# A change to a kernel

A Trainium2 kernel in raw Bass. Each change is traced through the code before it is run; then its result is given, and at the end why.

## The inputs

From the reference program:

~~~python
D_MODEL = 1024
BATCH = 1
SEQ = 512
DEPTH = 2
N_A = DEPTH // 2
N_B = DEPTH - N_A
POOL_WINDOWS = (2, 4, 8, 16)
POOL_GROUPS = len(POOL_WINDOWS)
GROUP_W = D_MODEL // POOL_GROUPS
MLA_HEADS = 8
QK_NOPE = 128
QK_ROPE = 64
V_HEAD = 128
Q_RANK = 768
KV_RANK = 256
ROPE_THETA = 10000.0
ATTN_SCALE = 1.0 / math.sqrt(QK_NOPE + QK_ROPE)
Q_BLOCK = 128
PEER_HEADS = 8
N_KEYS = 128
N_EXPERTS = N_KEYS * N_KEYS
PEER_TOPK = 16
PEER_DQ = 256
PEER_DHALF = PEER_DQ // 2
TOKEN_CHUNK = 128
PLE_DIM = 256
EPS = 1e-6
kernel_name = 'yoco_pool_mla_peer_ple_trunk'
_drawn_inputs = setup_inputs
def setup_inputs(seed: int = 0) -> dict:
    key = jax.random.key(seed)
    ks = jax.random.split(key, 24)
    f32 = jnp.float32
    def nrm(k, shape, fan_in):
        return jax.random.normal(k, shape, f32) * (fan_in ** -0.5)
    def gain(k, shape):
        return 1.0 + 0.02 * jax.random.normal(k, shape, f32)
    D = D_MODEL
    return {
        'x': jax.random.normal(ks[0], (BATCH, SEQ, D), f32),
        'p': jax.random.normal(ks[1], (DEPTH, BATCH, SEQ, PLE_DIM), f32),
        'positions': jax.random.randint(ks[2], (BATCH, 1), 0, 1024, jnp.int32) + jnp.arange(SEQ, dtype=jnp.int32)[None, :],
        'mix_norm': gain(ks[3], (DEPTH, D)),
        'ffn_norm': gain(ks[4], (DEPTH, D)),
        'pool_w': nrm(ks[5], (N_A, POOL_GROUPS, GROUP_W, GROUP_W), GROUP_W),
        'pool_scale': gain(ks[6], (N_A, D)),
        'kv_in_norm': gain(ks[7], (D,)),
        'w_dkv': nrm(ks[8], (D, KV_RANK + QK_ROPE), D),
        'kv_norm': gain(ks[9], (KV_RANK,)),
        'w_ukv': nrm(ks[10], (KV_RANK, MLA_HEADS * (QK_NOPE + V_HEAD)), KV_RANK),
        'w_dq': nrm(ks[11], (N_B, D, Q_RANK), D),
        'q_norm': gain(ks[12], (N_B, Q_RANK)),
        'w_uq': nrm(ks[13], (N_B, Q_RANK, MLA_HEADS * (QK_NOPE + QK_ROPE)), Q_RANK),
        'w_o': nrm(ks[14], (N_B, MLA_HEADS * V_HEAD, D), MLA_HEADS * V_HEAD),
        'peer_wq': nrm(ks[15], (DEPTH, D, PEER_HEADS * PEER_DQ), D),
        'peer_keys': nrm(ks[16], (DEPTH, PEER_HEADS, 2, N_KEYS, PEER_DHALF), PEER_DHALF),
        'peer_u': nrm(ks[17], (DEPTH, N_EXPERTS, D), D),
        'peer_v': nrm(ks[18], (DEPTH, N_EXPERTS, D), PEER_HEADS),
        'ple_norm': gain(ks[19], (DEPTH, D)),
        'ple_wg': nrm(ks[20], (DEPTH, D, D), D),
        'ple_wp': nrm(ks[21], (DEPTH, PLE_DIM, D), PLE_DIM),
        'final_norm': gain(ks[22], (D,)),
    }
def setup_inputs(seed=0):
    import zlib
    import numpy as np
    out = dict(_drawn_inputs(seed))
    spreads = {}
    factors = {'kv_in_norm': 8.0, 'kv_norm': 7.98, 'q_norm': 8.0, 'ple_norm': 7.437, 'final_norm': 2.819}
    for name, (base, spread) in spreads.items():
        noise = np.random.default_rng([zlib.crc32(name.encode()), seed]).standard_normal(out[name].shape)
        drawn = base * np.exp(spread * noise) if base else spread * noise
        out[name] = __import__('jax').numpy.asarray(drawn.astype(out[name].dtype))
    for name, factor in factors.items():
        out[name] = (out[name] * factor).astype(out[name].dtype)
    return out
~~~

## The kernel

This version passes the check below. Parts that the changes do not touch are left out, as marked.

~~~python
import numpy as np
import concourse.bass as bass
from concourse import mybir
from contextlib import ExitStack
F32 = mybir.dt.float32
BF16 = mybir.dt.bfloat16
I32 = mybir.dt.int32
U32 = mybir.dt.uint32
ALU = mybir.AluOpType
ACT = mybir.ActivationFunctionType
AX = mybir.AxisListType.X
P = 128
S, D, DEPTH = 512, 1024, 2
NC = S // P
DB = D // P
PAIRS = DEPTH * NC
WINDOWS = (2, 4, 8, 16)
GW = D // len(WINDOWS)
H, NOPE, ROPE, VH = 8, 128, 64, 128
HEAD_PAIRS = H // 2
HALF = ROPE // 2
QR, KVR = 768, 256
SCALE = 1.0 / float(np.sqrt(NOPE + ROPE))
PH, TOPK = 8, 16
KSEL = PH * TOPK
NEXP = P * P
PLE = 256
EPS = 1e-6
LOW = -3.0e38
RING = 2
EXTRA = 3
PIECE = 2048
GROUP = 2
SLOTS = 9
DIAGS = 7
GATHERS = PAIRS * KSEL
LATE = 12
NEAR = 3 * D // 2
RANKED = 2
# ... lines 40 to 45 stand in the diff
FULL_ROWS, SHORT = 4, 4
FULL = FULL_ROWS * TOPK
CANDS = FULL + (TOPK - FULL_ROWS) * SHORT
G_KV, G_MIX1, G_PLE, G_CKV, G_Q = 0, DB, 2 * DB, 4 * DB, 4 * DB + KVR // P
G_MIX0 = G_Q + QR // P
G_FFN0 = G_MIX0 + DB
G_WIDTH = G_FFN0 + DB
# ... lines 53 to 68 left out
PLACED = [
# ... lines 70 to 147 left out
def incs(stage, g0, n):
    second = 1 if n == 2 else 0
    return {
        "pool": dict(normed=n, t_filled=n, t_copied=n, x_ready=n, pooled=n - 1, b_copied=0 if g0 else 1),
        "fnorm": dict(normed=n, hp_ready=n, t_filled=n if g0 else 2, t_copied=n if g0 else 2, gain_spread=1),
        **{name: dict(idx_ready=1) for name in RANKS},
        "latent": dict(normed=2 * n, hat_ready=n, t_filled=n + 1, t_copied=n + 1, m_copied=1, b_copied=1),
        "keys": dict(m_copied=2, b_copied=2),
        "dq": dict(normed=n, m_copied=1, b_copied=1, t_filled=n, t_copied=n),
        "uq": dict(m_copied=1, b_copied=1),
        "uqp": dict(m_copied=1, b_copied=1, t_filled=n, t_copied=n),
        "heads": dict(m_copied=2),
        "wo": dict(x_ready=n),
        "residual": dict(x_ready=1),
        "enorm": dict(normed=n, hat_ready=n, t_filled=n, t_copied=n),
# ... lines 163 to 169 stand in the diff
    }.get(stage, {})
def totals():
    count, at = {}, {}
    for st in SCHEDULE:
        at[st[:2]] = dict(count)
        for name, n in incs(*st).items():
            count[name] = count.get(name, 0) + n
    return at, count
# ... lines 178 to 184 left out
def before(name, stage, g0):
    return AT[stage, g0].get(name, 0)
# ... lines 187 to 202 left out
def homes():
    found, turns, taken, loads, last_wq, last_in = [], [0, 0], {}, {}, 0, {}
    for (name, g0, i), n in PIECES.items():
# ... lines 206 to 224 left out
        if (name, g0, i) == ("w_o", PAIRS - 2, 3):
# ... lines 226 to 230 left out
def placed_parts(g):
    placed = [[] for _ in range(KSEL)]
    for name, g0, n, units in PLACED[g][0]:
        st = name, g0, n
        first = PARTS[st] - len(units)
        for i, unit in enumerate(units):
            placed[unit].append((st, first + i))
# ... lines 238 to 244 stand in the diff
def adds_on_dve(n):
    return DVE_DONE[n + 1]
def adds_on_pe(n):
    return n + 1 - DVE_DONE[n + 1]
def dots_and_adds():
    dots, adds, done, late = [], {}, 0, []
# ... lines 251 to 256 left out
    for n in range(GATHERS):
# ... lines 258 to 271 left out
def added_by(n):
    return ADDS[max(m for m in DVE_ADDED if m <= n)]
def run_between(stages, gather, close_pair=None):
    running, spread = {}, []
    def step():
        if spread:
            (stage, g0, n), part = spread[0]
            ended = next(running[stage, g0, n], "ended")
            if ended != STEP:
                assert part < PARTS[stage, g0, n] - 1 or ended == "ended", (stage, part)
                spread.clear()
# ... lines 283 to 287 left out
        stage, g0, n = st
# ... lines 289 to 309 left out
def trunk(nc, consts, pools, gcols, gains, positions, x, pT, uv, near, far, weights, keys, out):
    ctx = ExitStack()
    with ctx:
        def sb(name, shape, dt=F32):
            return ctx.enter_context(nc.sbuf_tensor(name, shape, dt))
        def sem(name):
            return ctx.enter_context(nc.semaphore(name))
        W2 = GROUP * P
        X = sb("X", [P, NC, D])
# ... lines 319 to 330 left out
        HP = sb("HP", [P, D])
        A = sb("A", [P, 2, D])
        TT = sb("TT", [P, DB, W2])
        TU = sb("TU", [P, DB, W2])
        SC = sb("SC", [P, PIECE])
# ... lines 336 to 342 left out
        slot = [sb(f"slot{i}", [P, 2 * D]) for i in range(SLOTS)]
        places = {"ring": ring, "slot": slot, "extra": extra, "KV": [KV[:, i * PIECE:(i + 1) * PIECE] for i in range(4)],
                  "KT": [KT[:, :, 2 * P:4 * P]]}
        diag = [sb(f"diag{i}", [P, P]) for i in range(DIAGS)]
# ... lines 347 to 350 left out
        gate = sb("gate", [P, RANKED, KSEL])
# ... lines 352 to 356 left out
        half_f = sb("half_f", [P, 2, KSEL])
        shifted = sb("shifted", [P, PH, TOPK])
        gsum = sb("gsum", [P, PH])
        grec = sb("grec", [P, PH])
        amax = sb("amax", [P, NC * H])
        nmax = sb("nmax", [P, NC * H])
        asum = sb("asum", [P, NC * H])
# ... lines 364 to 372 stand in the diff
        inv = cst[:, C_INV:C_INV + HALF]
        eps = cst[:, C_EPS:C_EPS + 1]
        def ps(name, width):
            return ctx.enter_context(nc.psum_tensor(name, [P, width], F32))
        acc = ps("acc", D)
        M = ps("M", D)
        T = ps("T", D)
        B = ps("B", D)
        MB = (M, B)
        blocks = "p (b t) -> p b t"
        sq_out = A[:, 1, D // 2:D].bitcast(BF16)
# ... lines 384 to 402 left out
        cst_loaded, cols_loaded = sem("cst_loaded"), sem("cols_loaded")
        rows_of_gains_loaded, scale_spread = sem("rows_of_gains_loaded"), sem("scale_spread")
        pools_loaded, positions_loaded, one_ready = sem("pools_loaded"), sem("positions_loaded"), sem("one_ready")
        zeros_ready, pe_warmed = sem("zeros_ready"), sem("pe_warmed")
        later_pools_loaded = sem("later_pools_loaded")
        half_pooled, half_ready = sem("half_pooled"), sem("half_ready")
        x_loaded = [sem(f"x_loaded{c}") for c in range(NC)]
        w_loaded = {"ring": [sem(f"ring_loaded{i}") for i in range(RING)],
                    "KV": [sem(f"kept_loaded{i}") for i in range(4)], "KT": [sem("held_loaded")],
                    "extra": [sem(f"extra_loaded{i}") for i in range(EXTRA)],
                    "slot": [sem(f"slot_loaded{i}") for i in range(SLOTS)]}
        keys_loaded = sem("keys_loaded")
        pt_loaded = sem("pt_loaded")
        gain_spread = sem("gain_spread")
        weights_used, last_embedded = sem("weights_used"), sem("last_embedded")
        normed = sem("normed")
        hat_ready, hp_ready, x_ready = sem("hat_ready"), sem("hp_ready"), sem("x_ready")
        t_filled = sem("t_filled")
        t_copied, m_copied, b_copied = sem("t_copied"), sem("m_copied"), sem("b_copied")
        squared, mixed, pooled = sem("squared"), sem("mixed"), sem("pooled")
        att_scored, att_maxed, att_exped = sem("att_scored"), sem("att_maxed"), sem("att_exped")
        att_normed, att_turned, att_copied, att_out = (sem("att_normed"), sem("att_turned"),
                                                       sem("att_copied"), sem("att_out"))
        gate_shifted, gate_exped = sem("gate_shifted"), sem("gate_exped")
        idx_ready, gate_ready = sem("idx_ready"), sem("gate_ready")
        rows_loaded = [sem(f"rows_loaded{i}") for i in range(SLOTS)]
        dotted_or_added, gelued, weighted = sem("dotted_or_added"), sem("gelued"), sem("weighted")
        diag_ready, pe_added = sem("diag_ready"), sem("pe_added")
        out_ready, out_stored = sem("out_ready"), sem("out_stored")
# ... lines 432 to 437 stand in the diff
        late_rows = ([extra[1 + i // 4][:, 512 * (i % 4):512 * (i % 4) + 512] for i in range(4 * (EXTRA - 1))] +
                     [SC[:, 512 * i:512 * i + 512] for i in range(4)])
        late_loaded = [sem(f"late_loaded{i}") for i in range(LATE)]
        def weight_of(n):
            late = n - (GATHERS - LATE)
            return best[:, 0, late:late + 1] if late >= 0 else w[:, n % SLOTS:n % SLOTS + 1]
        def used(name, g0, i):
            return PIECES[name, g0, i] + 1
        def norm_number(stage, g0, i=0):
            return before("normed", stage, g0) + i
        block = ctx.enter_context(nc.Block())
        @block.sync
        def _(sp):
            sp.dma_start(X[:, 0, :], x[0:P, :]).then_inc(x_loaded[0], 16)
# ... lines 452 to 456 left out
            for (name, g0, i), n in PIECES.items():
                if name == "ple_wp":
                    width, c = GROUP * P, g0 % NC
                    if groups:
                        sp.wait_ge(weights_used, last_wp)
                    if g0 < PAIRS - GROUP:
                        normed_by = "fnorm", g0 + GROUP
                        sp.wait_ge(t_filled, before("t_filled", *normed_by) + GROUP)
# ... lines 465 to 467 left out
                if had is not None and not there:
                    sp.wait_ge(weights_used, had + 1)
# ... lines 470 to 483 left out
                if n == FIRST_PIECES - 1:
                    sp.dma_start(KV[:, 4 * P:12 * P], pools[:, 4 * P:12 * P]).then_inc(later_pools_loaded, 16)
                    sp.dma_start(pos_i[:], positions).then_inc(positions_loaded, 16)
                    for c in range(1, NC):
                        sp.dma_start(X[:, c, :], x[c * P:(c + 1) * P, :]).then_inc(x_loaded[c], 16)
# ... lines 489 to 491 left out
        def _(pool):
            nc.gpsimd.memset(diag[0][:], 0.0).then_inc(zeros_ready, 1)
            nc.gpsimd.memset(rooted[:, :], 1.0).then_inc(one_ready, 1)
            for g in range(PAIRS):
                for k in range(KSEL):
                    if k in ranks_of(g):
                        pool.wait_ge(idx_ready, before("idx_ready", ranks_of(g)[k], g) + 1)
                    n, s = g * KSEL + k, (g * KSEL + k) % SLOTS
                    if n < SLOTS:
                        if s > FIRST_SLOT:
                            pool.wait_ge(weights_used, s - FIRST_SLOT + 2)
                    elif on_dve(n - SLOTS):
                        pool.wait_ge(dotted_or_added, ADDS[n - SLOTS])
                    else:
                        pool.wait_ge(pe_added, adds_on_pe(n - SLOTS))
                    width = 2 * D if n < GATHERS - LATE else NEAR
                    nc.gpsimd.indirect_dma_start(
                        out=slot[s][:, 0:width], out_offset=None, in_=uv[g // NC] if n < GATHERS - LATE else near,
                        in_offset=bass.IndirectOffsetOnAxis(ap=idx[:, g % RANKED, k:k + 1], axis=0),
# ... lines 511 to 517 stand in the diff
                    in_offset=bass.IndirectOffsetOnAxis(ap=idx[:, (PAIRS - 1) % RANKED, k:k + 1], axis=0),
                ).then_inc(late_loaded[i], 16)
        @block.tensor
        def _(pe):
            def piece(name, g0, i):
                where, h, loads, _, _ = HOMES[PIECES[name, g0, i]]
                pe.wait_ge(w_loaded[where][h], 16 * (loads + 1))
                return places[where][h]
            def transposes(src, n, width=P, at=0):
                for b in range(n):
                    last = nc.tensor.transpose(T[0:width, at + b * P:at + (b + 1) * P],
                                               src[:, b * width:(b + 1) * width], ident)
                return last
# ... lines 531 to 536 left out
            def products(g0, n, name, pieces, lhsT, kb, cols, at=lambda i: i * 256):
                for i in pieces:
# ... lines 539 to 543 left out
                    last.then_inc(weights_used, 1)
# ... lines 545 to 548 left out
            def warm(times, dst=acc, by=diag[0][:]):
                for _ in range(times):
                    last = nc.tensor.matmul(dst[:, 0:P], by, by, start=True, stop=True)
                return last
            def spread(dst, row, halves=(0, 1)):
                for half in halves:
                    at = ROWS + 2 * row + half
# ... lines 556 to 559 left out
            def gain_stage(g, n):
                pe.wait_ge(m_copied, before("m_copied", "gain", g))
                spread(M, 3).then_inc(gain_spread, 1)
                yield
            def renorm_stage(g, n):
                pe.wait_ge(t_copied, before("t_copied", "renorm", g))
                spread(T, 1 + g // NC).then_inc(gain_spread, 1)
                yield
                yield
                pe.wait_ge(hp_ready, before("hp_ready", "renorm", g) + 1)
            def pool_stage(g0, n):
# ... lines 571 to 577 left out
                for i in range(n):
# ... lines 579 to 592 left out
                    last.then_inc(t_filled, 1)
                    if g == 0:
                        warm(WARM_AGAIN).then_inc(pe_warmed, 1)
# ... lines 596 to 610 left out
                    last.then_inc(pooled if i < n - 1 else weights_used, 1)
            def fnorm_stage(g0, n):
                if g0 == 0:
                    yield
                    pe.wait_ge(t_copied, before("t_copied", "fnorm", 0))
                    for half in range(2):
                        pe.wait_ge((half_ready, x_ready)[half], 1)
                        transposes(X[:, 0, half * 512:half * 512 + 512], 4, at=half * 512).then_inc(t_filled, 1)
# ... lines 619 to 630 left out
            def asks_stage(half, g0, n):
                stage, width = f"asks{half}", n * P
                lo = place_of(g0) * P
# ... lines 634 to 650 left out
                def scores(p):
# ... lines 652 to 657 left out
                    for i in range(n):
                        for e in range(2):
                            at = (p % 2) * 512 + (2 * i + e) * P
# ... lines 661 to 673 left out
            def latent_stage(g0, n):
                t0 = before("t_copied", "latent", g0)
# ... lines 676 to 724 left out
            def uq_stage(g0, n):
                pe.wait_ge(t_copied, before("t_copied", "uq", g0))
                wait_mb("uq", g0)
                for q in range(4):
                    wp = piece("w_uq_nope", g0, q)
                    for e in range(2):
                        if e:
                            yield STEP
                        at = (2 * (q % 2) + e) * W2
# ... lines 734 to 737 left out
                    last.then_inc(weights_used, 1)
                    yield
            def uqp_stage(g0, n):
# ... lines 741 to 744 left out
                for i in range(n):
# ... lines 746 to 748 left out
                    transposes(qpe[i], H, ROPE).then_inc(t_filled, 1)
# ... lines 750 to 798 left out
            def enorm_stage(g0, n):
                for i in range(n):
# ... lines 801 to 803 left out
                    transposes(A[:, i, :], DB).then_inc(t_filled, 1)
            def gates_stage(g0, n):
                pe.wait_ge(t_copied, before("t_copied", "gates", g0))
                wait_mb("gates", g0, n)
                for i in range(4):
# ... lines 809 to 813 left out
                    last.then_inc(weights_used, 1)
                    yield
            def half_product(ch, i, wp):
                half, k0 = i // 2, 4 * (i % 2)
                for k in range(4):
                    last = nc.tensor.matmul(MB[ch][:, half * 512:half * 512 + 512],
                                            TT[:, k0 + k, ch * P:(ch + 1) * P], wp[:, k * 512:k * 512 + 512],
                                            start=(k0 + k == 0), stop=(k0 + k == DB - 1))
                return last
            def wp_stage(g0, n):
                pe.wait_ge(b_copied, before("b_copied", "wp", g0))
                wp = piece("ple_wp", g0 - 1, 0)
                for half in range(2):
                    if half:
                        yield STEP
                    last = product(B[:, half * 512:half * 512 + 512], pt, 1, wp[:, half * 1024:half * 1024 + 1024],
                                   2, 512)
                last.then_inc(last_embedded, 1)
                yield
# ... lines 833 to 846 stand in the diff
                wait_mb("add", g0, n)
                wp = piece("ple_wp", g0, 0)
                for i in range(n):
                    if i:
                        yield STEP
# ... lines 852 to 854 left out
                last.then_inc(weights_used, 1)
                yield
            stages = dict(pool=pool_stage, fnorm=fnorm_stage, asks0=lambda g, n: asks_stage(0, g, n),
# ... lines 858 to 860 left out
                          gain=gain_stage, renorm=renorm_stage)
            def gather(n):
                if on_dve(n):
                    return
                g, k = divmod(n, KSEL)
                mine = [m for m in range(g * KSEL, (g + 1) * KSEL) if not on_dve(m)]
                if n == mine[0] and g:
                    pe.wait_ge(x_ready, before("x_ready", "residual", g - 1) + 1)
                s = n % SLOTS
                pe.wait_ge(diag_ready, adds_on_pe(n))
                whole = [m for m in mine if m < GATHERS - LATE]
                for half in range(2 if n in whole else 1):
# ... lines 873 to 879 stand in the diff
                if n >= GATHERS - WARM_LAST:
                    warm(2, M, ident)
            run_between(stages, gather)
        @block.scalar
        def _(act):
            def norms(stage, g0, srcs, width, i=0):
                n = norm_number(stage, g0, i)
                for j, src in enumerate(srcs):
# ... lines 888 to 890 left out
                    nc.scalar.activation(sq_out[:, 0:width], src, ACT.Square, accum_out=ss[:, n + j:n + j + 1]
# ... lines 892 to 895 left out
                nc.scalar.activation(rms[:, n:n + len(srcs)], ss[:, n:n + len(srcs)], ACT.Sqrt, bias=eps,
                                     scale=1.0 / width).then_inc(normed, len(srcs))
            def rows(g0, n):
                return [X[:, (g0 + i) % NC, :] for i in range(n)]
            def pool_stage(g0, n):
# ... lines 901 to 903 left out
                if g0 == 0:
                    act.wait_ge(scale_spread, 1)
                    nc.scalar.activation(pool_scale, B[:, :], ACT.Copy).then_inc(b_copied, 1)
                yield
            def gain_stage(g, n):
                yield
                act.wait_ge(gain_spread, before("gain_spread", "gain", g) + 1)
                act.wait_ge(weights_used, used("wq", PAIRS - 2, 7))
                nc.scalar.activation(final_gain, M[:, :], ACT.Copy).then_inc(m_copied, 1)
            def fnorm_stage(g0, n):
# ... lines 914 to 918 left out
                for i in range(n):
                    yield
                    act.wait_ge(t_filled, before("t_filled", "fnorm", g0) + i + 1)
                    lo = place_of(g0 + i) * P
                    nc.scalar.activation(TT[:, :, lo:lo + P], T[:, :].rearrange(blocks, t=P), ACT.Copy
                                         ).then_inc(t_copied, 1)
            def asks_stage(half, g0, n):
                stage = f"asks{half}"
                for p in range(4):
                    yield
                    act.wait_ge(weights_used, used("wq", g0, 4 * half + p))
                    if p >= 2:
                        act.wait_ge(t_filled, before("t_filled", stage, g0) + p - 1)
                    nc.scalar.activation(asked[:, p % 2, :, 0:n * P],
                                         (B, M)[p % 2][:, :].rearrange("p (e t) -> p e t", e=2)[:, :, 0:n * P],
                                         ACT.Copy).then_inc((b_copied, m_copied)[p % 2], 1)
# ... lines 935 to 938 left out
            def rank_stage(name, g, n):
# ... lines 940 to 943 left out
                if g == 0:
                    r = norm_number("fnorm", 0)
                    act.wait_ge(hp_ready, 1)
# ... lines 947 to 950 left out
            def latent_stage(g0, n):
# ... lines 952 to 955 left out
                act.wait_ge(weights_used, used("w_dkv", g0, 0))
                yield from norms("latent", g0, [MB[i][:, 0:KVR] for i in range(n)], KVR, n)
            def keys_stage(g0, n):
                c = g0 % NC
                yield
                act.wait_ge(weights_used, used("w_ukv_k", g0, 0))
                for i in range(2):
                    nc.scalar.activation(KT[:, 4 * i:4 * i + 4, c * P:(c + 2) * P], MB[i][:, :].rearrange(blocks, t=W2),
                                         ACT.Copy).then_inc(copied[i], 1)
                yield
                act.wait_ge(weights_used, used("w_ukv_v", g0, 0))
                for i in range(n):
                    nc.scalar.activation(V[:, c + i, :], MB[i][:, :], ACT.Copy).then_inc(copied[i], 1)
            def dq_stage(g0, n):
                for _ in range(3):
                    yield
                act.wait_ge(weights_used, used("w_dq", g0, 2))
                yield from norms("dq", g0, [MB[i][:, 0:QR] for i in range(n)], QR)
            def uq_stage(g0, n):
                for half in range(2):
                    yield
                    yield
                    act.wait_ge(weights_used, used("w_uq_nope", g0, 2 * half + 1))
                    nc.scalar.activation(hat_of[g0][:, 4 * half:4 * half + 4, :], MB[half][:, :].rearrange(blocks, t=W2),
                                         ACT.Copy).then_inc(copied[half], 1)
            def uqp_stage(g0, n):
                for _ in range(3):
                    yield
                for i in range(n):
                    yield
                    act.wait_ge(t_filled, before("t_filled", "uqp", g0) + i + 1)
                    nc.scalar.activation(QPT[:, :, i * P:(i + 1) * P], T[0:ROPE, :].rearrange(blocks, t=P), ACT.Copy
                                         ).then_inc(t_copied, 1)
            def heads_stage(g, n):
# ... lines 990 to 992 left out
                at = (g % GROUP) * P
                def copy(k):
# ... lines 995 to 997 left out
                    nc.scalar.activation(probT[:, :, 0:width], T[:, :].rearrange("p (e s) -> p e s", e=2)[:, :, 0:width],
                                         ACT.Copy).then_inc(att_copied, 1)
                def exp(k):
                    act.wait_ge(att_maxed, pair0 + k + 1)
                    for e in range(2):
                        n = c * H + 2 * k + e
                        nc.scalar.activation(prob[:, k % 2, e, 0:width], B[:, e * 512:e * 512 + width], ACT.Exp,
                                             bias=nmax[:, n:n + 1], scale=SCALE, accum_out=asum[:, n:n + 1]
# ... lines 1006 to 1023 left out
            def gates_stage(g0, n):
                for _ in range(4):
                    yield
                act.wait_ge(weights_used, used("ple_wg", g0, 3))
                for i in range(n):
                    nc.scalar.activation(A[:, i, :], MB[i][:, :], ACT.Sigmoid).then_inc(copied[i], 1)
# ... lines 1030 to 1037 left out
                        c = (g0 + i) % NC
                        act.wait_ge(out_ready, c + 1)
                        act.dma_start(out[c * P:(c + 1) * P, :], outs[c]).then_inc(out_stored, 16)
            def tail_stage(g0, n):
                c = g0 % NC
                act.wait_ge(half_summed, 2)
# ... lines 1044 to 1063 stand in the diff
                yield
            stages = dict(pool=pool_stage, fnorm=fnorm_stage, asks0=lambda g, n: asks_stage(0, g, n),
                          asks1=lambda g, n: asks_stage(1, g, n), trig=trig_stage,
                          rank0=lambda g, n: rank_stage("rank0", g, n), rank1=lambda g, n: rank_stage("rank1", g, n),
                          rank_a=lambda g, n: rank_stage("rank_a", g, n), rank_b=lambda g, n: rank_stage("rank_b", g, n),
                          rank_c=lambda g, n: rank_stage("rank_c", g, n),
                          rank_d=lambda g, n: rank_stage("rank_d", g, n),
                          rank_e=lambda g, n: rank_stage("rank_e", g, n),
                          latent=latent_stage, keys=keys_stage, dq=dq_stage, uq=uq_stage, uqp=uqp_stage,
                          heads=heads_stage, enorm=enorm_stage, gates=gates_stage, add=add_stage, tail=tail_stage,
                          gain=gain_stage)
            def gather(n):
                g, k = divmod(n, KSEL)
# ... lines 1077 to 1082 stand in the diff
                nc.scalar.activation(weight_of(n), act_a[:, s:s + 1], ACT.Copy, scale=gate[:, g % RANKED, k:k + 1]
                                     ).then_inc(weighted, 1)
                if not on_dve(n):
                    if adds_on_pe(n) == DIAGS:
                        act.wait_ge(pe_warmed, 1)
                    act.wait_ge(weighted, n + 1)
                    if not slot_frees_diag(n) and adds_on_pe(n) > DIAGS:
                        act.wait_ge(pe_added, adds_on_pe(n) - DIAGS)
                    nc.scalar.activation(diag[adds_on_pe(n) % DIAGS][:], ident, ACT.Copy, scale=weight_of(n)
                                         ).then_inc(diag_ready, 1)
            act.wait_ge(one_ready, 1)
            nc.scalar.activation(rooted[:, :], rooted[:, :], ACT.Sqrt)
# ... lines 1095 to 1097 left out
        def _(dve):
            steps = [0]
            def step(ins):
                ins.then_inc(dve_steps, 1)
                steps[0] += 1
            def settle():
                dve.wait_ge(dve_steps, steps[0])
            def reciprocal_rms(stage, g0, i=0):
                n = norm_number(stage, g0, i)
                dve.wait_ge(normed, n + 1)
# ... lines 1108 to 1110 left out
            def columns(at, n):
                return gc[:, at:at + n].unsqueeze(2).broadcast_to([P, n, P])
            def pool_stage(g0, n):
                def mix(i):
                    g = g0 + i
                    r = reciprocal_rms("pool", g0, i)
                    if g >= 2:
                        dve.wait_ge(t_filled, before("t_filled", "pool", g0) + i)
                    nc.vector.tensor_scalar(hpool[:, g % 2, :], X[:, g, :], r, None, ALU.mult).then_inc(mixed, 1)
                def turned(i):
                    if g0 + i == 0:
                        dve.wait_ge(cols_loaded, 16)
                    dve.wait_ge(t_filled, before("t_filled", "pool", g0) + i + 1)
                    nc.vector.tensor_tensor(
                        TP.rearrange("p a (b t) -> p a b t", t=P), T[:, :].rearrange("p (a b t) -> p a b t", a=2, t=P),
                        gc[:, G_MIX0:G_MIX0 + DB].rearrange("p (a b) -> p a b", a=2).unsqueeze(3)
                        .broadcast_to([P, 2, DB // 2, P]), ALU.mult).then_inc(t_copied, 1)
                def product_done(i):
                    if i < n - 1:
                        dve.wait_ge(pooled, before("pooled", "pool", g0) + i + 1)
                    else:
                        dve.wait_ge(weights_used, used("pool_w", g0, 0))
                def add_first():
                    dve.wait_ge(b_copied, 1)
                    for half in range(2):
                        at = slice(half * 512, half * 512 + 512)
# ... lines 1137 to 1168 left out
            def fnorm_stage(g0, n):
                yield
                if g0 == 0:
                    for half in range(2):
                        dve.wait_ge(t_filled, before("t_filled", "fnorm", 0) + half + 1)
                        nc.vector.tensor_tensor(TT[:, 4 * half:4 * half + 4, 0:P],
                                                T[:, half * 512:half * 512 + 512].rearrange(blocks, t=P),
                                                columns(G_FFN0 + 4 * half, 4), ALU.mult).then_inc(t_copied, 1)
                for i in range(n):
# ... lines 1178 to 1183 left out
                    nc.vector.scalar_tensor_tensor(HN[i] if g else HP[:, :], X[:, g % NC, :], r, (M if g else acc)[:, :],
                                                   ALU.mult, ALU.mult).then_inc(hp_ready, 1)
# ... lines 1186 to 1329 left out
            def rope(dst, src, heads, c, tmp):
# ... lines 1331 to 1337 left out
                lo, hi = slice(0, HALF), slice(HALF, ROPE)
# ... lines 1339 to 1345 left out
            def latent_stage(g0, n):
                c, t0 = g0 % NC, before("t_filled", "latent", g0)
# ... lines 1348 to 1353 left out
                for i in range(n):
                    yield
                    dve.wait_ge(t_filled, t0 + i + 1)
                    at = slice(i * P, (i + 1) * P)
# ... lines 1358 to 1379 left out
            def dq_stage(g0, n):
                for _ in range(4):
                    yield
                for i in range(n):
# ... lines 1384 to 1386 left out
                    nc.vector.tensor_scalar(A[:, i, 0:QR], MB[i][:, 0:QR], r, None, ALU.mult).then_inc(copied[i], 1)
                nb = QR // P
                for i in range(n):
                    yield
                    dve.wait_ge(t_filled, before("t_filled", "dq", g0) + i + 1)
                    nc.vector.tensor_tensor(TT[:, 0:nb, i * P:(i + 1) * P], T[:, 0:QR].rearrange(blocks, t=P),
                                            columns(G_Q, nb), ALU.mult).then_inc(t_copied, 1)
            def uqp_stage(g0, n):
                yield
                yield
                dve.wait_ge(weights_used, used("w_uq_pe", g0, 1))
# ... lines 1398 to 1433 left out
            def wo_stage(g0, n):
                for _ in range(4):
                    yield
                dve.wait_ge(weights_used, used("w_o", g0, 3))
                for i in range(n):
                    c = (g0 + i) % NC
                    nc.vector.tensor_tensor(X[:, c, :], X[:, c, :], MB[i][:, :], ALU.add).then_inc(x_ready, 1)
                    if i < n - 1:
                        yield STEP
            def residual_stage(g, n):
                dve.wait_ge(pe_added, adds_on_pe((g + 1) * KSEL - 1))
                dve.wait_ge(dotted_or_added, added_by((g + 1) * KSEL - 1))
                nc.vector.tensor_tensor(X[:, g % NC, :], X[:, g % NC, :], acc[:, :], ALU.add).then_inc(x_ready, 1)
                yield
            def enorm_stage(g0, n):
                yield
                for i in range(n):
# ... lines 1451 to 1453 left out
                    nc.vector.tensor_scalar(A[:, i, :], X[:, (g0 + i) % NC, :], r, None, ALU.mult).then_inc(hat_ready, 1)
                for i in range(n):
                    yield
                    dve.wait_ge(t_filled, before("t_filled", "enorm", g0) + i + 1)
                    nc.vector.tensor_tensor(TT[:, :, i * P:(i + 1) * P], T[:, :].rearrange(blocks, t=P),
                                            columns(G_PLE + (g0 // NC) * DB, DB), ALU.mult).then_inc(t_copied, 1)
            def add_stage(g0, n):
                yield
                dve.wait_ge(weights_used, used("ple_wp", g0, 0))
                for i in range(n):
                    name = ("m_copied", "b_copied")[i]
                    dve.wait_ge(copied[i], before(name, "add", g0))
                    nc.vector.tensor_tensor(A[:, i, :], A[:, i, :], MB[i][:, :], ALU.mult).then_inc(copied[i], 1)
                    yield STEP
                for i in range(n):
                    c, name = (g0 + i) % NC, ("m_copied", "b_copied")[i]
                    dve.wait_ge(copied[i], before(name, "add", g0) + 1)
                    nc.vector.tensor_tensor(X[:, c, :], X[:, c, :], A[:, i, :], ALU.add).then_inc(x_ready, 1)
                    if i < n - 1:
                        yield STEP
                if g0 >= NC:
                    yield
                    yield
                    if g0 == NC:
                        dve.wait_ge(m_copied, before("m_copied", "gain", PAIRS - 1) + 1)
                    for i in range(n):
                        c = (g0 + i) % NC
                        r = reciprocal_rms("add", g0, i)
                        nc.vector.scalar_tensor_tensor(outs[c], X[:, c, :], r, final_gain, ALU.mult, ALU.mult
                                                       ).then_inc(out_ready, 1)
            def tail_stage(g0, n):
                c = g0 % NC
                halves = [slice(half * 512, half * 512 + 512) for half in range(2)]
                def add_far(i):
                    n = GATHERS - LATE + i
                    dve.wait_ge(late_loaded[i], 16)
                    dve.wait_ge(weighted, n + 1)
# ... lines 1491 to 1527 stand in the diff
                settle()
                for at in halves:
                    nc.vector.tensor_scalar(outs[c][:, at], outs[c][:, at], out_rstd[:, 0:1], None, ALU.mult
                                            ).then_inc(out_ready, 1)
                yield
            stages = dict(pool=pool_stage, fnorm=fnorm_stage, asks0=lambda g, n: asks_stage(0, g, n),
# ... lines 1534 to 1541 left out
                          renorm=renorm_stage)
            late = []
            def add_late():
                while late:
                    n = late.pop()
                    g, k = divmod(n, KSEL)
                    s, Xc = n % SLOTS, X[:, g % NC, :]
                    dve.wait_ge(weighted, n + 1)
                    if n - 1 in ADDS and ADDS[n - 1] > DOTS[n]:
                        dve.wait_ge(dotted_or_added, ADDS[n - 1])
                    nc.vector.scalar_tensor_tensor(Xc, slot[s][:, D:2 * D], w[:, s:s + 1], Xc,
                                                   ALU.mult, ALU.add).then_inc(dotted_or_added, 1)
            def gather(n):
                g, k = divmod(n, KSEL)
# ... lines 1556 to 1567 stand in the diff
                    late.append(n)
            def close_pair(g):
                add_late()
            dve.wait_ge(cst_loaded, 16)
            step(nc.vector.tensor_scalar(place[:], iota, float(P), None, ALU.mult))
            settle()
# ... lines 1574 to 1603 left out
     w_o, peer_wq, peer_keys, peer_u, peer_v, ple_norm, ple_wg, ple_wp, final_norm) = (
# ... lines 1605 to 1653 left out
~~~

## The check

Each version is built for the chip and then run in the instruction-level simulator with its race detector on. The run must end, and the outputs must be finite and agree with the reference within bounds. A version can fail by a data race, a semaphore race, a deadlock, NaN or inf, wrong values, a read of memory that it has not written, or a refusal by the build. The simulator fills memory that was never written with NaN and refuses most reads of bytes that still belong to an earlier tile. The race detector takes semaphore waits and drains, with what follows from them, as order. Queue order serves between TensorE's matmuls and transposes, except in the row-tile case below; on another engine it does not order a compute instruction's write after an earlier compute instruction's read, whatever the distance. It also counts as data races, when nothing orders them, two engines on one PSUM bank and 32-partition quadrant, reads included; two matmuls from different row tiles of one tiling mode into one bank and quadrant; and two Pool instructions in which different Q7 cores both read or both write the same 16 partitions, the cores being counted from each operand's start partition. A wait on an engine's compute instruction covers its earlier compute instructions. Most reads of SBUF or PSUM bytes last written under another tensor's name are refused, padding included.

## Change 1, to the kernel above

~~~diff
--- before.py
+++ after.py
@@ -40,6 +40,10 @@
 DESCRIPTORS = 2048
 ROWS = 64
 WARM, WARM_AGAIN, WARM_LAST = 7, 3, 5
+FAR_ON_PE = (5, 6)
+FAR_ORDER = FAR_ON_PE + tuple(i for i in range(LATE) if i not in FAR_ON_PE)
+HP_MOVES = GATHERS - KSEL + 40
+TAIL_COLUMNS = ((0, 512), (512, 768), (768, 1024))
 STEP = "step"
 C_IDENT, C_MASK, C_IOTA, C_INV, C_EPS = 0, P, 2 * P, 2 * P + TOPK, 2 * P + TOPK + HALF
 C_WIDTH = C_EPS + 1
@@ -163,7 +167,7 @@
         "gates": dict(m_copied=1, b_copied=second),
         "add": dict(m_copied=1, b_copied=second, x_ready=n, normed=n if g0 >= NC else 0),
         "renorm": dict(hp_ready=1, gain_spread=1),
-        "tail": dict(normed=1, t_filled=2, t_copied=2),
+        "tail": dict(normed=1, t_filled=4, t_copied=4),
         "gain": dict(m_copied=1, gain_spread=1),
         "asks0": dict(b_copied=2, m_copied=2, t_filled=4, t_copied=4),
         "asks1": dict(b_copied=2, m_copied=2, t_filled=4, t_copied=4),
@@ -238,7 +242,7 @@
     return placed
 def on_dve(n):
     g, k = divmod(n, KSEL)
-    return n < GATHERS - LATE and PLACED[g][1][k] == "D"
+    return n == GATHERS - 1 or (n < GATHERS - LATE and PLACED[g][1][k] == "D")
 DVE_DONE = [0]
 for _n in range(GATHERS):
     DVE_DONE.append(DVE_DONE[-1] + on_dve(_n))
@@ -364,9 +368,9 @@
         arec = sb("arec", [P, NC * H])
         pos_i = sb("pos_i", [P, NC], I32)
         pos_f = sb("pos_f", [P, NC])
-        single = sb("single", [P, 7])
-        out_ss, out_rms = single[:, 0:2], single[:, 2:4]
-        rooted, out_bias, out_rstd = single[:, 4:5], single[:, 5:6], single[:, 6:7]
+        single = sb("single", [P, 9])
+        out_ss, out_rms = single[:, 0:3], single[:, 3:5]
+        rooted, out_bias, out_rstd = single[:, 5:6], single[:, 6:8], single[:, 8:9]
         ident = cst[:, C_IDENT:C_IDENT + P]
         mask = cst[:, C_MASK:C_MASK + P]
         iota = cst[:, C_IOTA:C_IOTA + TOPK]
@@ -432,6 +436,7 @@
         dve_steps = sem("dve_steps")
         half_summed, hat_scaled, half_gated, half_added = (sem("half_summed"), sem("hat_scaled"), sem("half_gated"),
                                                            sem("half_added"))
+        hp_moved, columns_multiplied = sem("hp_moved"), sem("columns_multiplied")
         out_squared, out_biased, out_rooted = sem("out_squared"), sem("out_biased"), sem("out_rooted")
         trig_shifted, trig_done = sem("trig_shifted"), sem("trig_done")
         copied = (m_copied, b_copied)
@@ -511,7 +516,7 @@
                     ).then_inc(rows_loaded[s], 16)
             pool.wait_ge(weights_used, used("ple_wp", PAIRS - 2, 0))
             pool.wait_ge(last_embedded, 1)
-            for i in range(LATE):
+            for i in FAR_ORDER:
                 k = KSEL - LATE + i
                 nc.gpsimd.indirect_dma_start(
                     out=late_rows[i], out_offset=None, in_=far,
@@ -833,14 +838,34 @@
             def tail_stage(g0, n):
                 t0 = before("t_copied", "tail", g0)
                 pe.wait_ge(t_copied, t0)
+                for i in FAR_ON_PE:
+                    pe.wait_ge(late_loaded[i], 16)
+                    nc.tensor.matmul(acc[:, 512:D], diag[adds_on_pe(GATHERS - LATE + i) % DIAGS][:], late_rows[i],
+                                     start=False, stop=(i == FAR_ON_PE[-1])).then_inc(pe_added, 1)
+                wg = [piece("ple_wg", g0, i) for i in range(4)]
+                def gated(k, lo, hi):
+                    at = (k % 4) * 512 + lo % 512
+                    return nc.tensor.matmul(M[:, lo:hi], TT[:, k, 0:P], wg[2 * (lo // 512) + k // 4][:, at:at + hi - lo],
+                                            start=(k == 0), stop=(k == DB - 1))
                 for half in range(2):
                     pe.wait_ge(half_summed, half + 1)
-                    transposes(X[:, g0 % NC, half * 512:half * 512 + 512], 4, at=half * 512).then_inc(t_filled, 1)
+                    for quarter in (2 * half, 2 * half + 1):
+                        at = quarter * GW
+                        transposes(X[:, g0 % NC, at:at + GW], 2, at=at).then_inc(t_filled, 1)
                     if half == 0:
-                        warm(5, M, ident)
-                    pe.wait_ge(t_copied, t0 + half + 1)
-                    for i in (half, half + 2):
-                        half_product(0, i, piece("ple_wg", g0, i)).then_inc(weights_used, 1)
+                        warm(2, M, ident)
+                        for quarter in range(2):
+                            pe.wait_ge(t_copied, t0 + quarter + 1)
+                            for lo in (0, 512):
+                                for k in (2 * quarter, 2 * quarter + 1):
+                                    gated(k, lo, lo + 512)
+                    else:
+                        for lo, hi in TAIL_COLUMNS:
+                            for k in range(4, DB):
+                                if lo == 0 and k % 2 == 0:
+                                    pe.wait_ge(t_copied, t0 + k // 2 + 1)
+                                last = gated(k, lo, hi)
+                            last.then_inc(columns_multiplied, 1)
                 yield
             def add_stage(g0, n):
                 pe.wait_ge(pt_loaded, 16 * (EMBED_GROUPS.index(g0) + 1))
@@ -873,7 +898,8 @@
                     last = nc.tensor.matmul(acc[:, half * 512:half * 512 + 512],
                                             diag[adds_on_pe(n) % DIAGS][:],
                                             slot[s][:, D + half * 512:D + half * 512 + 512],
-                                            start=(n == mine[0]), stop=(n == (whole if half else mine)[-1]))
+                                            start=(n == mine[0]),
+                                            stop=(n == (whole if half else mine)[-1] and not (half and g == PAIRS - 1)))
                 last.then_inc(pe_added, 1)
                 if n == GATHERS - WARM_LAST:
                     wait_mb("tail", PAIRS - 1, 1)
@@ -1044,20 +1070,20 @@
                 yield from norms("tail", g0, rows(g0, 1), D)
                 nc.scalar.activation(out_rms[:, 0:1], ident[:, 0:1], ACT.Sigmoid)
                 act.wait_ge(hat_scaled, 1)
-                for half in range(2):
-                    at = slice(half * 512, half * 512 + 512)
-                    act.wait_ge(weights_used, used("ple_wg", g0, 2 + half))
-                    nc.scalar.activation(A[:, 0, at], M[:, at], ACT.Sigmoid,
+                for j, (lo, hi) in enumerate(TAIL_COLUMNS):
+                    act.wait_ge(columns_multiplied, j + 1)
+                    nc.scalar.activation(A[:, 0, lo:hi], M[:, lo:hi], ACT.Sigmoid,
                                          scale=rstd[:, norm_number("tail", g0):norm_number("tail", g0) + 1]
                                          ).then_inc(half_gated, 1)
-                    if half:
-                        nc.scalar.activation(out_rms[:, 0:1], out_ss[:, 0:1], ACT.Sqrt)
-                    act.wait_ge(half_added, half + 1)
-                    nc.scalar.activation(sq_out[:, at], X[:, c, at], ACT.Square, accum_out=out_ss[:, half:half + 1]
-                                         ).then_inc(out_squared, 1)
-                    act.wait_ge(out_squared, half + 1)
-                act.wait_ge(out_biased, 1)
-                nc.scalar.activation(out_rms[:, 1:2], out_ss[:, 1:2], ACT.Sqrt, bias=out_bias[:, 0:1], scale=1.0 / D
+                    if j < 2:
+                        act.wait_ge(half_added, j + 1)
+                        nc.scalar.activation(sq_out[:, lo:hi], X[:, c, lo:hi], ACT.Square, accum_out=out_ss[:, j:j + 1]
+                                             ).then_inc(out_squared, 1)
+                act.wait_ge(out_squared, 2)
+                nc.scalar.activation(out_rms[:, 0:1], out_ss[:, 0:1], ACT.Sqrt)
+                act.wait_ge(out_squared, 3)
+                act.wait_ge(out_biased, 2)
+                nc.scalar.activation(out_rms[:, 1:2], out_ss[:, 2:3], ACT.Sqrt, bias=out_bias[:, 1:2], scale=1.0 / D
                                      ).then_inc(out_rooted, 1)
                 act.wait_ge(out_ready, NC)
                 act.dma_start(out[c * P:(c + 1) * P, 0:D // 2], outs[c][:, 0:D // 2]).then_inc(out_stored, 16)
@@ -1077,6 +1103,10 @@
                 s = n % SLOTS
                 if k in ranks_of(g):
                     act.wait_ge(gate_ready, before("idx_ready", ranks_of(g)[k], g) + 1)
+                if n == HP_MOVES:
+                    act.wait_ge(t_copied, before("t_copied", "tail", g))
+                    act.wait_ge(hp_ready, before("hp_ready", "renorm", g) + 1)
+                    nc.scalar.activation(T[:, :], HP[:, :], ACT.Copy).then_inc(hp_moved, 1)
                 act.wait_ge(dotted_or_added, DOTS[n])
                 nc.scalar.activation(act_a[:, s:s + 1], a[:, s:s + 1], ACT.Gelu_apprx_tanh).then_inc(gelued, 1)
                 act.wait_ge(gelued, n + 1)
@@ -1491,37 +1521,51 @@
                     settle()
                     return nc.vector.scalar_tensor_tensor(X[:, c, halves[1]], late_rows[i], weight_of(n),
                                                           X[:, c, halves[1]], ALU.mult, ALU.add)
-                for i in range(2):
-                    step(add_far(i))
+                near_half, far_half = halves
                 dve.wait_ge(pe_added, adds_on_pe(GATHERS - 1))
-                nc.vector.tensor_tensor(X[:, c, halves[0]], X[:, c, halves[0]], acc[:, halves[0]], ALU.add
-                                        ).then_inc(half_summed, 1)
-                for i in range(2, 4):
-                    step(add_far(i))
-                for half in range(2):
-                    dve.wait_ge(t_filled, before("t_filled", "tail", g0) + half + 1)
-                    nc.vector.tensor_tensor(TT[:, 4 * half:4 * half + 4, 0:P],
-                                            T[:, half * 512:half * 512 + 512].rearrange(blocks, t=P),
-                                            columns(G_PLE + DB + 4 * half, 4), ALU.mult).then_inc(t_copied, 1)
-                    if half == 0:
-                        for i in range(4, LATE - 1):
+                dve.wait_ge(dotted_or_added, added_by(GATHERS - 1))
+                step(nc.vector.tensor_tensor(X[:, c, near_half], X[:, c, near_half], acc[:, near_half], ALU.add))
+                dve.wait_ge(weighted, GATHERS)
+                settle()
+                s = (GATHERS - 1) % SLOTS
+                nc.vector.scalar_tensor_tensor(X[:, c, near_half], slot[s][:, D:D + 512], weight_of(GATHERS - 1),
+                                               X[:, c, near_half], ALU.mult, ALU.add).then_inc(half_summed, 1)
+                for quarter in range(4):
+                    if quarter == 2:
+                        dve.wait_ge(pe_added, adds_on_pe(GATHERS - 1) + len(FAR_ON_PE))
+                        step(nc.vector.tensor_tensor(X[:, c, far_half], X[:, c, far_half], acc[:, far_half], ALU.add))
+                        for i in FAR_ORDER[len(FAR_ON_PE):-1]:
                             step(add_far(i))
-                        add_far(LATE - 1).then_inc(half_summed, 1)
+                        add_far(FAR_ORDER[-1]).then_inc(half_summed, 1)
+                    dve.wait_ge(t_filled, before("t_filled", "tail", g0) + quarter + 1)
+                    nc.vector.tensor_tensor(TT[:, 2 * quarter:2 * quarter + 2, 0:P],
+                                            T[:, quarter * GW:quarter * GW + GW].rearrange(blocks, t=P),
+                                            columns(G_PLE + DB + 2 * quarter, 2), ALU.mult).then_inc(t_copied, 1)
                 m = norm_number("tail", g0)
                 dve.wait_ge(normed, m + 1)
                 nc.vector.reciprocal(rstd[:, m:m + 1], rms[:, m:m + 1]).then_inc(hat_scaled, 1)
                 dve.wait_ge(half_summed, 2)
                 dve.wait_ge(last_embedded, 1)
-                for half, at in enumerate(halves):
-                    dve.wait_ge(half_gated, half + 1)
+                for j, (lo, hi) in enumerate(TAIL_COLUMNS):
+                    at = slice(lo, hi)
+                    dve.wait_ge(half_gated, j + 1)
                     step(nc.vector.tensor_tensor(A[:, 0, at], A[:, 0, at], B[:, at], ALU.mult))
                     settle()
                     nc.vector.tensor_tensor(X[:, c, at], X[:, c, at], A[:, 0, at], ALU.add).then_inc(half_added, 1)
-                    dve.wait_ge(half_added, half + 1)
+                    dve.wait_ge(half_added, j + 1)
+                    if j == 2:
+                        nc.vector.tensor_tensor_reduce(
+                            out=SC[:, at], in0=X[:, c, at], in1=X[:, c, at], scale=1.0, scalar=0.0,
+                            op0=ALU.mult, op1=ALU.add, accum_out=out_ss[:, 2:3]).then_inc(out_squared, 1)
                     step(nc.vector.tensor_tensor(outs[c][:, at], X[:, c, at], final_gain[:, at], ALU.mult))
-                    if half == 0:
+                    if j == 0:
                         dve.wait_ge(out_squared, 1)
-                        nc.vector.tensor_scalar(out_bias[:, :], out_ss[:, 0:1], 1.0 / D, EPS, ALU.mult, ALU.add
+                        nc.vector.tensor_scalar(out_bias[:, 0:1], out_ss[:, 0:1], 1.0 / D, EPS, ALU.mult, ALU.add
+                                                ).then_inc(out_biased, 1)
+                    if j == 1:
+                        dve.wait_ge(out_squared, 2)
+                        dve.wait_ge(out_biased, 1)
+                        nc.vector.tensor_scalar(out_bias[:, 1:2], out_ss[:, 1:2], 1.0 / D, out_bias[:, 0:1], ALU.mult, ALU.add
                                                 ).then_inc(out_biased, 1)
                 dve.wait_ge(out_rooted, 1)
                 step(nc.vector.reciprocal(out_rstd[:, :], out_rms[:, 1:2]))
@@ -1556,12 +1600,11 @@
                 s = n % SLOTS
                 if n == GATHERS - 1:
                     add_late()
-                    dve.wait_ge(pe_added, adds_on_pe(GATHERS - LATE - 1))
-                    dve.wait_ge(dotted_or_added, added_by(GATHERS - 1))
-                    step(nc.vector.tensor_tensor(X[:, g % NC, 512:D], X[:, g % NC, 512:D], acc[:, 512:D], ALU.add))
+                if n == HP_MOVES + SLOTS:
+                    dve.wait_ge(hp_moved, 1)
                 dve.wait_ge(rows_loaded[s], 16 * (n // SLOTS + 1))
                 nc.vector.tensor_tensor_reduce(
-                    out=slot[s][:, 0:D], in0=slot[s][:, 0:D], in1=HP[:, :], scale=1.0, scalar=0.0,
+                    out=slot[s][:, 0:D], in0=slot[s][:, 0:D], in1=(HP if n < HP_MOVES + SLOTS else T)[:, :], scale=1.0, scalar=0.0,
                     op0=ALU.mult, op1=ALU.add, accum_out=a[:, s:s + 1]).then_inc(dotted_or_added, 1)
                 add_late()
                 if on_dve(n) and n < GATHERS - 1:
~~~

### Trace

1. The diff, hunk by hunk.
- Constants: `FAR_ON_PE = (5, 6)`, `FAR_ORDER`, `HP_MOVES`, `TAIL_COLUMNS`.
- `incs`: tail `t_filled` and `t_copied` go from 2 to 4.
- `on_dve`: true for the last gather.
- `single` grows to 9 columns; `out_ss` has 3, `out_bias` 2.
- New semaphores `hp_moved`, `columns_multiplied`.
- Pool: late DMAs issue in `FAR_ORDER`.
- PE tail: two far matmuls into `acc[:, 512:D]`, quarter transposes into T, `gated` matmuls into M.
- PE gather: `stop` dropped on the far half of the last pair.
- ACT tail: sigmoids of M by `TAIL_COLUMNS`, squares, roots.
- ACT gather: copy of HP into T.
- DVE tail: adds reordered, four T copies, third square into `SC`, two biases.
- DVE gather: dots read T; the early add of `acc[:, 512:D]` goes.

2. Numbers. `PAIRS` = 8, `KSEL` = 128, `GATHERS` = 1024, late gathers are 1012 to 1023. `HP_MOVES` = 1024 − 128 + 40 = 936; dots read T from 945. `FAR_ORDER` = 5, 6, 0, 1, 2, 3, 4, 7, 8, 9, 10, 11. Each PSUM tensor has 1024 fp32 columns, 4 KiB a partition, so two 2 KiB banks: columns 0:512 and 512:1024. All accesses below span 128 partitions, so all four quadrants.

3. HP into T. Is the copy ordered? ACT waits `t_copied` for every stage before the tail and `hp_ready` for the renorm of pair 7, then writes fp32, a legal PSUM write. DVE waits `hp_moved` at 945 before its first read; the dot has one PSUM input. The tail transposes wait `half_summed`, raised by a DVE instruction after dot 1023, which covers the earlier dots. If a T-using stage is placed after gather 936, ACT's `t_copied` wait could block; `PLACED` is left out. The renorm's DVE read of T is left out too.

4. Last gather on DVE. With P = `adds_on_pe(1023)`: `DVE_DONE[1024]` gains one, so P equals `adds_on_pe(1022)`. PE returns early at 1023, and `pe_added` stands at P after 1022. `dve.wait_ge(pe_added, adds_on_pe(GATHERS - 1))` is met. Slot 1023 % 9 = 6 holds `NEAR` = 1536 columns; the read `slot[s][:, D:D + 512]` ends at 1536, inside it. `weighted` ≥ 1024 orders the weight. Whether `ADDS` and `DVE_ADDED` include 1023 is in lines left out.

5. Far matmuls. Are diags 1017 and 1018 still intact? Later diag writes are 1019 to 1022, at most 5 steps past 1017, and `DIAGS` = 7, so neither index recurs; 1023 writes none. PE waited `diag_ready` for both in its gathers. The group in bank `acc[:, 512:D]` opened with `start` at `mine[0]`; `warm` at the end targets M, so the bits stay set and the matmuls accumulate. DVE's read of `acc[:, near_half]` is the other bank. DVE reads the far bank after `pe_added` ≥ P + 2. The ten other rows go through `add_far`, so all twelve are added once.

6. `weights_used`. The tail no longer raises it for its four `ple_wg` pieces. The two ACT waits on them are removed with it. Pool waits only for `("ple_wp", PAIRS - 2, 0)`. The order of `PIECES` is left out.

7. Quarter transposes, half 0. PE after `half_summed` ≥ 1:
- quarter 0 writes `T[:, 0:256]`, raises `t_filled` to f0 + 1;
- quarter 1 writes `T[:, 256:512]`, raises it to f0 + 2.

No wait stands between the two calls of `transposes(X[:, g0 % NC, at:at + GW], 2, at=at)`. DVE, quarter 0: `dve.wait_ge(t_filled, before("t_filled", "tail", g0) + quarter + 1)`, then reads `T[:, 0:256]`. Is that read ordered against PE's write of `T[:, 256:512]`? DVE has waited only for f0 + 1, which covers quarter 0. PE's first `t_copied` wait, t0 + 1, comes after quarter 1 and `warm(2, M, ident)`. Neither access waits for the other. Both lie in T's first bank. The Trainium skill, PSUM — Partial Sum Buffer, states that a different address in the same bank and quadrant still collides, and that guards go by bank and quadrant. The removed code raised `t_filled` once per 512 columns, a whole bank. The new pair is unordered on every schedule: a bank conflict between TensorE and VectorE.

8. Half 1 repeats it. Quarters 2 and 3 write 512:768 and 768:1024 back to back; DVE reads `T[:, 512:768]` at f0 + 3, while PE's wait for t0 + 3 comes only at k = 4, after quarter 3.

9. Gate matmuls, values. Half 0 issues k = 0, 1 for lo = 0 and 512, then k = 2, 3; `start` at k = 0 once per bank. Piece index `2 * (lo // 512) + k // 4` matches `half_product`'s split. For (768, 1024), k = 5: piece 3, at = 512 + 256 = 768, width 256. No `start` in half 1, so the narrower matmuls accumulate. Counts: `t_filled` 4, `t_copied` 4, matching `incs`.

10. M banks. PE writes `M[:, 512:768]`, raises `columns_multiplied` to 2, and continues with four matmuls into `M[:, 768:1024]` with no wait. ACT at j = 1 waits for 2 and reads `M[:, 512:768]`. Same bank, no order in either direction: a second conflict, met later than step 7.

11. Tail norms. `out_squared`: ACT gives 1 and 2; DVE's third follows its `out_squared` ≥ 2 wait at j = 1, so increments are ordered. `out_biased` reaches 2; the final root is (ss2 + ss1 + ss0)/D + EPS. `sq_out[:, 512:768]` in bf16 sits in `A[:, 1, ...]`, apart from `A[:, 0, ...]`. `SC[:, 768:1024]` is late row 9, read earlier by `add_far`; `dve.wait_ge(half_summed, 2)` covers that read. `out_rms[:, 0:1]` is rewritten after ACT's `out_squared` ≥ 2 wait, which covers the earlier sigmoid. Where `outs` lives is left out.

12. Deadlock in the tail. DVE copies quarters 0 and 1 before needing P + 2, which PE raises at the tail's start; `half_summed` 2 precedes PE's quarter 2; PE's waits t0 + 1 and t0 + 2 are met before it. The chain has no cycle in the printed lines.

13. Weighing. The operands checked are legal, and the counts agree. Certain on every schedule: the T bank pair of step 7, then step 8, then the M pair of step 10. Open, on omitted lines: a block at gather 936 and the handling of 1023 in `ADDS`. The forecast is a data race, first on T's first bank, between the quarter 1 transposes and DVE's quarter 0 read.

Verdict before the run: it fails with a data race (chance of passing: 4 in 100).

### Result

The version failed with a data race.

~~~text
PsumBankConflict: PSUM bank conflict (core 0): DVE READ(T) and the earlier PE WRITE(T) both use PSUM bank 4, partitions 0-31, and nothing orders them: the earlier instruction is PE instruction #3395 and engine DVE is only synchronized with PE instructions through #3393.
Prior Instruction I-8950 :  PE Matmult out=[dt.float32@T_set+384:[[1024, 128], [1, 128]]] in=[dt.float32@cst_set:[[305, 128], [1, 128]], dt.float32@X_set+3456:[[4096, 128], [1, 128]]] start_tensor_calc=True stop_tensor_calc=True is_transpose=True tile_size=(128, 128) tile_position=(0, 0)  update:S[t_filled]++1
Current Instruction I-20824 : DVE TensorTensor wait:S[t_filled]>=71 out=[dt.float32@TT_set:[[2048, 128], [256, 2], [1, 128]]] in=[dt.float32@T_set:[[1024, 128], [1, 256]], dt.float32@gc_set+24:[[56, 128], [1, 2], [0, 128]]] op=AluOpType.mult  update:S[t_copied]++1
~~~

## Trying a fix

Step 7: PE #3395 at `T_set+384` is quarter 1's second block; DVE's `t_filled` ≥ 71 read of `T[:, 0:256]` covers PE only through #3393, and both touch bank 4. Steps 8 and 10 repeat it. Adjacent quarters need different banks; ACT must await M's second bank.

~~~diff
--- before.py
+++ after.py
@@ -852,5 +852,6 @@
                     for quarter in (2 * half, 2 * half + 1):
                         at = quarter * GW
-                        transposes(X[:, g0 % NC, at:at + GW], 2, at=at).then_inc(t_filled, 1)
+                        transposes(X[:, g0 % NC, at:at + GW], 2, at=512 * (quarter % 2) + GW * (quarter // 2)
+                                   ).then_inc(t_filled, 1)
                     if half == 0:
                         warm(2, M, ident)
@@ -1072,5 +1073,5 @@
                 act.wait_ge(hat_scaled, 1)
                 for j, (lo, hi) in enumerate(TAIL_COLUMNS):
-                    act.wait_ge(columns_multiplied, j + 1)
+                    act.wait_ge(columns_multiplied, (1, 3, 3)[j])
                     nc.scalar.activation(A[:, 0, lo:hi], M[:, lo:hi], ACT.Sigmoid,
                                          scale=rstd[:, norm_number("tail", g0):norm_number("tail", g0) + 1]
@@ -1540,5 +1541,6 @@
                     dve.wait_ge(t_filled, before("t_filled", "tail", g0) + quarter + 1)
                     nc.vector.tensor_tensor(TT[:, 2 * quarter:2 * quarter + 2, 0:P],
-                                            T[:, quarter * GW:quarter * GW + GW].rearrange(blocks, t=P),
+                                            T[:, 512 * (quarter % 2) + GW * (quarter // 2):
+                                              512 * (quarter % 2) + GW * (quarter // 2) + GW].rearrange(blocks, t=P),
                                             columns(G_PLE + DB + 2 * quarter, 2), ALU.mult).then_inc(t_copied, 1)
                 m = norm_number("tail", g0)
~~~

Quarters 0 and 2 use T's first bank, 1 and 3 its second. PE's existing waits for t0 + 1 and t0 + 2 order DVE's first two reads before quarters 2 and 3 reuse the banks. ACT reads M's second bank only after all three column groups are multiplied. No count or space total changes, and PE waits for nothing new, so no cycle appears. The remaining risk is a later fault in the tail, chiefly where `outs` lives or the final sum of squares. Chance of passing: 85 in 100.

The patched version stopped with an error in the simulator.

~~~text
RuntimeError: I-8978: start=False matmul into M outside an open accumulation group in that PSUM bank (none started, already stopped, or the data belongs to another group): missing start=True?
~~~

### A second try, on top of the first

The run stops on an error that the first patch did not address: no bank conflict is reported in it, and an accumulation group fault shows. The message names a `start=False` matmul into M outside an open group. `gated` sets `start` only at k = 0, so one 512-column group opens in M's second bank in half 0. In half 1 the change splits that bank into (512, 768) and (768, 1024), but `stop=(k == DB - 1)` fires at k = 7 of each. The first stop closes the bank's group before the third range starts at k = 4. From I-8950, two warm, eight gated, four transposes, eight gated and five waits end at I-8977, so I-8978 is that matmul if waits are numbered too. The repair is to close the group once, on the range ending the bank; a second start would clear the bits and lose the partial sums.

~~~diff
--- before.py
+++ after.py
@@ -847,5 +847,5 @@
                     at = (k % 4) * 512 + lo % 512
                     return nc.tensor.matmul(M[:, lo:hi], TT[:, k, 0:P], wg[2 * (lo // 512) + k // 4][:, at:at + hi - lo],
-                                            start=(k == 0), stop=(k == DB - 1))
+                                            start=(k == 0), stop=(k == DB - 1 and hi % 512 == 0))
                 for half in range(2):
                     pe.wait_ge(half_summed, half + 1)
~~~

The range ending at 512 stops the first bank and the range ending at 1024 stops the second; the one ending at 768 leaves it open. ACT reads the second bank only at `columns_multiplied` ≥ 3, after that stop. No semaphore or address changes. The far matmuls on `acc` already stop once. The risk is that the group is tracked by columns, leaving 512:768 open when ACT reads it, or that a fault appears later in the tail's sums or output. Chance of passing: 80 in 100.

The patched version passed the check.

The run confirms the three T and M edits and the single stop together; no hunk was tested alone, and the patched version was not run on a chip. T's quarters keep their overlap in separate banks. ACT's read of `M[:, 512:768]` now waits for the third column group, which gives up the overlap that the shared bank forbade. The conflicts are cured.

## Why change 1 failed

The deciding rule is in the Trainium skill, PSUM — Partial Sum Buffer: two engines on one bank and quadrant collide even at different addresses. Before the change, one `t_filled` increment per 512 columns handed over a whole T bank, and `weights_used` did so for M.

The second fault has another rule: in this kernel the simulator wants every `start=False` matmul inside an open group of its bank, so only the last matmul of the group may stop. That page says that `last_mm` has no observable effect on trn2, so the early stop itself would not have changed the sums there. The second patch taken alone only meets the simulator's rule; the first patch removes the conflicts that a chip would meet.

A chip would be harmed by the T and M conflicts where the accesses overlap in time: the page gives a `PSUM_COLLISION` error and mostly wrong data for the reader.

The trace in hindsight. Step 7 decided it: it named the bank, the pair and the missing wait, and the message reports that pair. In step 6, "Pool waits only for" is too narrow: Pool also has `pool.wait_ge(weights_used, s - FIRST_SLOT + 2)` in its first `SLOTS` gathers, which does not bear on the tail. Step 9 looked at `start` and the accumulation but not at `stop`, so it missed the group that the first of two ranges closes in M's second bank; the second run showed it.

Steps 3, 4, 6 and 11 left points open on left-out lines. The first run reached the tail's first T copy, so ACT's `t_copied` wait at gather 936 did not block (step 3). The patched version passed with the gather code, the renorm stage, the handling of gather 1023, the `weights_used` counts and the home of `outs` unchanged, which closes those doubts for the simulator. The conflicts of steps 8 and 10 were not reported, since the first run stopped earlier; the patch mends both places.

To carry over. When a PSUM producer and consumer handoff is split into pieces narrower than 512 fp32 columns, map each piece to its bank, check that the reader of one piece is ordered against the writer of the next piece in that bank and 32-partition quadrant. Where the pieces of one bank and the same 32-partition quadrants hold partial sums at the same time, treat them as one accumulation group: one start on its first matmul and one stop on its last.
